# A change to a kernel

A Trainium2 kernel in Tile. Each change is traced through the code before it is run; then its result is given, and at the end why.

## The inputs

From the reference program:

~~~python
D_MODEL = 2048
BATCH = 1
SEQ = 1024
DEPTH = 1
D_MIX = D_MODEL
RET_HEAD_DIM = 128
RET_HEADS = (D_MIX // 2) // RET_HEAD_DIM
RET_WIDTH = RET_HEADS * RET_HEAD_DIM
RET_CHUNK = 128
RET_THETA = 10000.0
RET_DECAY_BASE = 5
GN_EPS = 1e-5
ATT_HEAD_DIM = 128
ATT_HEADS = (D_MIX - RET_WIDTH) // ATT_HEAD_DIM
ATT_KV_HEADS = 2
ATT_WIDTH = ATT_HEADS * ATT_HEAD_DIM
ATT_KV_WIDTH = ATT_KV_HEADS * ATT_HEAD_DIM
WINDOW = 128
ATT_BLOCK = 128
ROPE_THETA = 500000.0
ROPE_DIMS = ATT_HEAD_DIM // 4
NORM_EPS = 1e-6
MASK_VALUE = -1e30
D_IN_PROJ = 4 * RET_WIDTH + 2 * ATT_WIDTH + 2 * ATT_KV_WIDTH
kernel_name = "hybrid_retention_window_gqa_block"
_drawn_inputs = setup_inputs
def setup_inputs(seed: int = 0) -> dict:
    key = jax.random.key(seed)
    ks = jax.random.split(key, 10)
    x = jax.random.normal(ks[0], (BATCH, SEQ, D_MODEL), jnp.float32)
    w_in = jax.random.normal(ks[1], (DEPTH, D_MODEL, D_IN_PROJ), jnp.float32) * (D_MODEL ** -0.5)
    w_out = jax.random.normal(ks[2], (DEPTH, D_MIX, D_MODEL), jnp.float32) * (D_MIX ** -0.5)
    norm_w = 1.0 + 0.01 * jax.random.normal(ks[3], (DEPTH, D_MODEL), jnp.float32)
    exps = RET_DECAY_BASE + jnp.arange(RET_HEADS, dtype=jnp.float32)
    base_logit = jnp.log(2.0 ** exps - 1.0)
    decay_fwd = base_logit[None] + 0.01 * jax.random.normal(ks[4], (DEPTH, RET_HEADS), jnp.float32)
    decay_bwd = base_logit[None] + 0.01 * jax.random.normal(ks[5], (DEPTH, RET_HEADS), jnp.float32)
    gn_w = 1.0 + 0.01 * jax.random.normal(ks[6], (DEPTH, RET_WIDTH), jnp.float32)
    gn_b = 0.01 * jax.random.normal(ks[7], (DEPTH, RET_WIDTH), jnp.float32)
    sink = jax.random.normal(ks[8], (DEPTH, ATT_HEADS), jnp.float32)
    final_norm_w = 1.0 + 0.01 * jax.random.normal(ks[9], (D_MODEL,), jnp.float32)
    return {"x": x, "w_in": w_in, "w_out": w_out, "norm_w": norm_w,
            "decay_fwd": decay_fwd, "decay_bwd": decay_bwd, "gn_w": gn_w, "gn_b": gn_b,
            "sink": sink, "final_norm_w": final_norm_w}
def setup_inputs(seed=0):
    import zlib
    import numpy as np
    out = dict(_drawn_inputs(seed))
    spreads = {}
    factors = {'norm_w': 7.269, 'gn_w': 8.0, 'gn_b': 8.0, 'sink': 8.0, 'final_norm_w': 5.569}
    for name, (base, spread) in spreads.items():
        noise = np.random.default_rng([zlib.crc32(name.encode()), seed]).standard_normal(out[name].shape)
        drawn = base * np.exp(spread * noise) if base else spread * noise
        out[name] = __import__('jax').numpy.asarray(drawn.astype(out[name].dtype))
    for name, factor in factors.items():
        out[name] = (out[name] * factor).astype(out[name].dtype)
    return out
~~~

## The kernel

This version passes the check below. Parts that the changes do not touch are left out, as marked.

~~~python
from collections import deque
from contextlib import ExitStack
import concourse.bass as bass
import concourse.tile as tile
from concourse import mybir
from concourse.masks import make_identity
from concourse._compat import with_exitstack
F32 = mybir.dt.float32
F32R = mybir.dt.float32r
BF16 = mybir.dt.bfloat16
AF = mybir.ActivationFunctionType
ALU = mybir.AluOpType
AX = mybir.AxisListType
PSUM = bass.MemoryType.PSUM
DRAM = bass.MemoryType.DRAM
P = 128
S = 1024
D = 2048
KT = D // P
NT = S // P
HALF = 512
RH = 8
AH = 8
KVH = 2
GN_EPS = 1e-5
NORM_EPS = 1e-6
SCALE = float(P) ** -0.5
M = 4
PRODUCTS = (1, 2, 6, 5, 7, 3, 4)
ON_X = (1, 6, 7, 4)
BLOCKS = {
# ... lines 32 to 34 left out
T_RQ, T_RK, T_RV, T_RG, T_AQ, T_AK, T_AV, T_AG = 0, 8, 16, 24, 32, 40, 42, 44
EARLY = ("akv", "aq0", "aq1", "rk0", "rq0")
LATE = ("rv0", "rk1", "rq1", "rv1")
GATES = ("ag0", "ag1", "rg0", "rg1")
PHASES = ((0, EARLY), (1, EARLY + LATE), (0, LATE + GATES), (1, GATES))
AHEAD = 2
ORDERED = {getattr(mybir.EngineType, n) for n in ("PE", "SP", "Pool", "Activation", "DVE")}
# ... lines 42 to 48 left out
):
    nc = tc.nc
    x, w_in, w_out, out = x[0], w_in[0], w_out[0], out[0]
    const = ctx.enter_context(tc.tile_pool(name="const", bufs=1))
    dram = ctx.enter_context(tc.tile_pool(name="dram", bufs=1, space=DRAM))
    psp = ctx.enter_context(tc.tile_pool(name="psp", bufs=4, space=PSUM))
    def right(name):
        return tc.tile_pool(name=name, bufs=1, reuse_waits="tile", side="right")
    def pj():
        return psp.tile([P, HALF], F32, name="pj", tag="pj", bufs=4)
    def ax():
        return psp.tile([P, HALF], F32, name="ax", tag="ax", bufs=4)
    def low(dst, src, high):
        nc.vector.tensor_tensor(out=dst, in0=src, in1=high.bitcast(F32), op=ALU.subtract)
    def split(dst_h, dst_l, src):
        nc.scalar.copy(out=dst_h, in_=src)
        low(dst_l, src, dst_h)
    def add(dst, a, b):
        nc.vector.tensor_tensor(out=dst, in0=a, in1=b, op=ALU.add)
    def sub(dst, a, b):
        nc.vector.tensor_tensor(out=dst, in0=a, in1=b, op=ALU.subtract)
    def mm3(po, aH, aL, bH, bL, first=True, last=True, **kw):
        nc.tensor.matmul(po, aH, bH, start=first, stop=False, **kw)
        nc.tensor.matmul(po, aH, bL, start=False, stop=False, **kw)
        nc.tensor.matmul(po, aL, bH, start=False, stop=last, **kw)
    def blk(i, n=1):
        return slice(i * P, (i + n) * P)
    def half(i):
        return slice(i * HALF, (i + 1) * HALF)
    def chunks(t):
        return t.rearrange("p (c e) -> p c e", e=P)
    ctx.enter_context(tc.manual_schedule(engines={mybir.EngineType.PE, mybir.EngineType.SP, mybir.EngineType.Pool}))
    jobs = []
    def start(job):
        if next(job, True) is None:
            jobs.append(job)
    def tick():
        jobs[:] = [j for j in jobs if next(j, True) is None]
    def idle(n):
        for _ in range(n):
            yield
    def together(*parts):
        parts = list(parts)
        while parts:
            parts = [p for p in parts if next(p, True) is None]
            yield
    pr = [dram.tile([P, S], F32, name=f"pr{i}") for i in range(52)]
    mix = [dram.tile([P, S], F32, name=f"mix{i}") for i in range(KT)]
    kept = [{i: dram.tile([P, 2, M, HALF], F32R, name=f"kept{k}_{i}") for i in PRODUCTS} for k in range(2)]
    ident = const.tile([P, P], F32, name="ident")
    make_identity(nc, ident)
    vec_t = const.tile([P, KT + 2 * RH], F32, name="vec_t")
    nw, gw, gb = vec_t[:, 0:KT], vec_t[:, KT:KT + RH], vec_t[:, KT + RH:]
    rms = const.tile([P, NT], F32, name="rms")
    neg_half = const.tile([P, NT], F32, name="neg_half")
    nc.vector.memset(neg_half, -0.5)
    combp = ctx.enter_context(tc.tile_pool(name="comb", bufs=1))
    wp = ctx.enter_context(tc.tile_pool(name="wp", bufs=1))
    w_v = w_in.rearrange("(k p) c -> p k c", p=P)
    def comb_tile(i):
        return combp.tile([P, 2, M, HALF], F32R, name=f"c{i}", tag=f"c{i}")
    def ct():
        return wp.tile([P, HALF], F32, name="ct", tag="ct", bufs=8)
    def operand(src, k0=0, k1=M):
        wH, wL = (wp.tile([P, M, 2 * P], F32R, name=n, tag=n, bufs=AHEAD) for n in ("wH", "wL"))
        split(wH[:, k0:k1], wL[:, k0:k1], src[:, k0:k1])
        return wH, wL
    def quarter(part, b, n, k):
        t = wp.tile([P, M, 2 * P], F32, name=f"a{n}{k}", tag=f"a{n}{k}")
        k0, c0 = (2 * part + k - 1) * M, BLOCKS[b] + 2 * P * (n - 1)
        nc.sync.dma_start(out=t, in_=w_v[:, k0:k0 + M, c0:c0 + 2 * P])
        return t
    QUARTERS = ((1, 1), (1, 2), (2, 1), (2, 2))
    units = [(part, b) for part, blocks in PHASES for b in blocks]
    w_next = {}
    def operands():
        for u in range(len(units)):
# ... lines 126 to 139 left out
            def then(n, k):
                if u + 1 < len(units):
                    w_next[n, k] = quarter(*units[u + 1], n, k)
                else:
                    place_free(n, k)
# ... lines 145 to 147 left out
            s2 = wp.tile([P, M, 2 * P], F32, name="s2", tag="s2")
# ... lines 149 to 167 left out
        def sums():
            t1, t2 = tmp(), tmp()
            sub(t1, b12, b11)
            sub(t2, b22, t1)
            t.update({5: t1, 6: t2, 4: t2})
        def put(i):
            if i == 7:
                sub(b12, b22, b12)
            if i == 4:
                sub(t[4], b21, t[4])
            split(*sink(i), t[i])
# ... lines 179 to 182 left out
    def flush():
        for first, dst, t in stores:
            if first:
                nc.sync.dma_start(out=dst, in_=t)
            else:
                nc.gpsimd.dma_start(out=dst, in_=t, accum_op=ALU.add)
        stores.clear()
    def evict(b, i, a, bank, held):
        def store(n, m, t):
            stores.append((b not in seen, pr[BLOCKS[b] // P + 2 * n + a][:, half(m)], t))
# ... lines 193 to 203 left out
    ops, ready = operands(), deque()
    unscaled = []
    def prepare():
        if (op := next(ops, None)) is not None:
            ready.append(op)
    def first_block(b, of):
        ops_, t = {}, 0
        for m, order in ((0, QUARTERS), (1, QUARTERS[2:] + QUARTERS[:2])):
# ... lines 212 to 233 left out
    def project(on_done, on_free):
        for p, (part, blocks) in enumerate(PHASES):
            for b in blocks:
# ... lines 237 to 239 left out
                X, Y = [pj(), pj()], [pj(), pj()]
                held = {}
                for i in PRODUCTS:
# ... lines 243 to 245 left out
                    for k in range(M):
                        if k == M - 1:
                            flush()
                        for a in range(2):
                            w = blk(a)
                            mm3(bank[a], wH[:, k, w], wL[:, k, w], c[:, 0, k], c[:, 1, k],
                                k == 0 and i in (1, 2, 5), k == M - 1, skip_group_check=True)
# ... lines 253 to 262 left out
    PART = D // 2
    stp_ = ExitStack()
    st = stp_.enter_context(right("st"))
    src0 = st.tile([P, 2, M, S], F32, name="src", tag="src")
    xh = {}
    for i, of in ((7, [(t, 0) for t in range(4)]), (5, [(t, 1) for t in range(4)]), (6, [(4, 0), (4, 1), (5, 0), (5, 1)]),
                  (4, [(6, 0), (6, 1), (7, 0), (7, 1)])):
        xs = combp.tile([P, 4, PART], F32, name="xt", tag=f"c{i}")
        xh.update({of[j]: xs[:, j] for j in range(4)})
    junk = combp.tile([P, 2, PART], BF16, name="junk", tag="c3")
    def load_x(t, i, q=None):
        c = slice(0, PART) if q is None else half(q)
        nc.sync.dma_start(out=xh[t, i][:, c], in_=x[blk(t), i * PART:(i + 1) * PART][:, c])
    sums_of = {}
    def squares(t, i, act, q=None):
        if t not in sums_of:
            sums_of[t] = st.tile([P, 3], F32, name="ss", bufs=8)
        ss, c = sums_of[t], slice(0, PART) if q is None else half(q)
        to = 2 if i == 1 else q or 0
        if act:
            nc.scalar.activation(out=junk[:, 0, c], in_=xh[t, i][:, c], func=AF.Square, accum_out=ss[:, to:to + 1])
        else:
            nc.vector.tensor_tensor_reduce(out=junk[:, 1, c], in0=xh[t, i][:, c], in1=xh[t, i][:, c], scale=1.0, scalar=0.0,
                                           op0=ALU.mult, op1=ALU.add, accum_out=ss[:, to:to + 1])
        if i == 1:
            rs = rms[:, t:t + 1]
            if t < 4:
                nc.vector.tensor_tensor(out=ss[:, 0:1], in0=ss[:, 0:1], in1=ss[:, 1:2], op=ALU.add)
            nc.vector.scalar_tensor_tensor(out=rs, in0=ss[:, 0:1], scalar=D * NORM_EPS, in1=ss[:, 2:3], op0=ALU.add, op1=ALU.add)
            nc.gpsimd.tensor_tensor(out=rs, in0=rs, in1=neg_half[:, 0:1], op=ALU.pow)
    def scale_x(t):
        nc.vector.tensor_scalar(out=xh[t, 0], in0=xh[t, 0], scalar1=rms[:, t:t + 1], scalar2=None, op0=ALU.mult)
    def turn(dst, parts, k):
        pt = ax()
        for i, part in enumerate(parts):
            nc.tensor.transpose(pt[:, blk(i)], part, ident)
        nc.scalar.activation(out=dst, in_=pt, func=AF.Copy, scale=nw[:, k:k + 1])
    def turn_x(m, k):
        turn(src0[:, k // M, k % M, half(m)], [xh[4 * m + i, 0][:, blk(k)] for i in range(4)], k)
    def keep(part):
        for i in PRODUCTS:
            for hl in range(2):
                assert held_part[i] == part
                nc.sync.dma_start(out=kept[part][i][:, hl].bitcast(F32), in_=comb[i][:, hl].bitcast(F32))
                yield from idle(6 if part == 0 else 12)
        kept_parts.add(part)
    held_part, kept_parts = {}, set()
    parts = [[], []]
    def parts_of(part, src):
        parts[part] += [combine(*(src[:, s, 2 * j:2 * j + 2, half(m)] for s in range(2) for m in range(2)),
                                lambda: st.tile([P, 2, HALF], F32, name="tt", bufs=4),
                                lambda i, j=j: tuple(comb[i][:, hl, 2 * j:2 * j + 2] for hl in range(2))) for j in range(2)]
    def hold(i, part):
        comb[i] = comb_tile(i)
        held_part[i] = part
    def second_part():
        x2 = x[:, PART:].rearrange("s (h c) -> s h c", h=2)
        src = None
        for j in range(2):
            for m in range(2):
                xp = []
                for t in range(4 * m, 4 * m + 4):
                    xp.append(st.tile([P, 2, 2 * P], F32, name="xp", bufs=4))
                    nc.sync.dma_start(out=xp[-1], in_=x2[blk(t), :, 2 * P * j:2 * P * (j + 1)])
                yield from idle(10)
                for i in range(4):
                    nc.vector.tensor_scalar(out=xp[i], in0=xp[i], scalar1=rms[:, 4 * m + i:4 * m + i + 1], scalar2=None, op0=ALU.mult)
                yield from idle(3)
                if src is None:
                    src = st.tile([P, 2, M, S], F32, name="src", tag="src")
                for s in range(2):
                    for i in range(2):
                        turn(src[:, s, 2 * j + i, half(m)], [xp[t][:, s, blk(i)] for t in range(4)], (2 + s) * M + 2 * j + i)
                        yield
        parts_of(1, src)
# ... lines 338 to 340 left out
    vec = st.tile([KT + 2 * RH, P], F32, name="vec")
    all_manual = ExitStack()
    all_manual.enter_context(tc.manual_schedule(engines=ORDERED))
    for r0, n, of in ((0, KT, norm_w), (KT, RH, gn_w), (KT + RH, RH, gn_b)):
        nc.scalar.dma_start(out=vec[r0:r0 + n, :], in_=of[0].rearrange("(k p) -> k p", p=P))
    for t in range(4):
        load_x(t, 0, 0)
    w_next[1, 1] = quarter(*units[0], 1, 1)
    for t in range(4):
        load_x(t, 0, 1)
    w_next[1, 2] = quarter(*units[0], 1, 2)
    for t in range(4, NT):
        for i in range(2):
            load_x(t, i)
        if t in (5, 7):
            w_next[2, t // 2 - 1] = quarter(*units[0], 2, t // 2 - 1)
    for t in range(4):
        load_x(t, 1)
    def rotate(pool, table, sets):
        for m in range(2):
            cs = [pool.tile([P, HALF], F32, name=f"rt{k}") for k in range(2)]
            for k in range(2):
                nc.sync.dma_start(out=cs[k], in_=table[:, k, half(m)])
            for of in sets:
                ts = [pool.tile([P, HALF], F32, name=f"rx{k}") for k in range(2)]
                for t, runs in zip(ts, of):
                    n = runs[0][2]
                    for i, (c, r, _) in enumerate(runs):
                        nc.sync.dma_start(out=t[i * n:(i + 1) * n], in_=pr[c][r:r + n, half(m)])
                yield from idle(5)
                n = of[0][0][2]
                u = slice(0, n * len(of[0]))
                for t, f in zip(ts, cs):
                    nc.vector.tensor_tensor(out=t[u], in0=t[u], in1=f[u], op=ALU.mult)
                yield
                add(ts[0][u], ts[0][u], ts[1][u])
                yield from idle(2)
                for i, (c, r, _) in enumerate(of[0]):
                    nc.sync.dma_start(out=pr[c][r:r + n, half(m)], in_=ts[0][i * n:(i + 1) * n])
                yield
    def rotate_att(pool, *sets):
        return rotate(pool, rot_a, [([(c, 0, 32) for c in tiles], [(c, r, 16) for c in tiles for r in (16, 0)]) for tiles in sets])
    def transposed(src):
        for b in range(2):
            pt = ax()
            for t in range(4):
                nc.tensor.transpose(pt[:, blk(t)], src[:, blk(b * 4 + t)], ident)
            yield b, pt
# ... lines 389 to 391 left out
    def needs(*blocks):
        while not all(b in done for b in blocks):
            yield
        while clock[0] < max(since[b] for b in blocks) + 8:
            yield
    def attention():
        with right("att") as att:
            bnd = att.tile([P, 3 * P], F32, name="bnd")
            nc.sync.dma_start(out=bnd, in_=band)
            snk = att.tile([P, AH], F32, name="snk")
            nc.sync.dma_start(out=snk, in_=sink.to_broadcast([P, AH]))
            kv = {}
            def fetch(n, c):
                kv[n] = att.tile([P, S], F32, name="ld", bufs=2)
                nc.sync.dma_start(out=kv[n], in_=pr[c])
            def take_k():
                kv["k"] = kH, kL = [att.tile([P, S], F32R, name="k" + c) for c in "HL"]
                split(kH, kL, kv["ldk"])
            def take_v():
                kv["v"] = vH, vL = [att.tile([P, NT, P], F32R, name="v" + c) for c in "HL"]
                for b, pt in transposed(kv["ldv"]):
                    split(vH[:, 4 * b:4 * b + 4], vL[:, 4 * b:4 * b + 4], chunks(pt))
                    yield
            def heads(i):
                q = att.tile([P, 2, S], F32, name="q")
# ... lines 417 to 420 left out
                def window(n):
                    return max(n - 1, 0), min(n + 2, NT)
                def queries(n):
                    st["q", n] = qH, qL = [att.tile([P, 2, P], F32R, name="qb" + c, bufs=2) for c in "HL"]
                    split(qH, qL, q[:, :, blk(n)])
                def scores(n):
# ... lines 427 to 430 left out
                    for h in range(2):
                        sp = ax()
                        mm3(sp[:, 0:w], qH[:, h], qL[:, h], kH[:, lo * P:hi * P], kL[:, lo * P:hi * P])
                        st["s", n, h] = s = att.tile([P, 3 * P + 1], F32, name="s", bufs=4)
                        sink_h = snk[:, i + h:i + h + 1]
                        nm = att.tile([P, 1], F32, name="nm", bufs=4)
# ... lines 437 to 440 left out
                        den = att.tile([P, 1], F32, name="den", bufs=4)
# ... lines 442 to 444 left out
                def turn(n):
                    lo, hi = window(n)
                    st["p", n] = pH, pL = [att.tile([P, 3, 2, P], F32R, name="p" + c) for c in "HL"]
                    for h in range(2):
                        s, pt = st.pop(("s", n, h)), ax()
                        for j in range(hi - lo):
                            nc.tensor.transpose(pt[:, blk(j)], s[:, blk(j)], ident)
                        split(pH[:, 0:hi - lo, h], pL[:, 0:hi - lo, h], chunks(pt[:, 0:(hi - lo) * P]))
# ... lines 453 to 489 left out
            def later():
                yield from needs("aq1")
                yield from rotate_att(att, range(T_AQ + 4, T_AQ + 8))
# ... lines 493 to 505 left out
    lg, qd, kd, cd = (const.tile([P, H2], F32, name=n) for n in ("lg", "qd", "kd", "cd"))
    def decays():
        passing = wp.tile([P, 4 * H2 + 5], F32, name="passing", tag="ct", bufs=8)
# ... lines 509 to 533 left out
        nc.scalar.activation(out=kd[:, 0:RH], in_=lg[:, 0:RH], func=AF.Exp, scale=stp[:, 2:3])
        nc.scalar.activation(out=kd[:, RH:H2], in_=lg[:, RH:H2], func=AF.Exp, scale=stp[:, 3:4])
        nc.scalar.activation(out=cd, in_=lg, func=AF.Exp, scale=stp[:, 4:5])
        nc.vector.tensor_scalar(out=kd, in0=kd, scalar1=SCALE, scalar2=None, op0=ALU.mult)
    def retention():
        with right("ret") as ret:
            df = ret.tile([P, P], F32, name="df")
            db = ret.tile([P, P], F32, name="db")
# ... lines 542 to 545 left out
            rot = ret.tile([P, 2, S], F32, name="rot")
            HP = P // 2
            def fetch(name, c, h):
                t = ret.tile([P, S], F32, name=name, tag=name)
                nc.sync.dma_start(out=t, in_=pr[c + h])
                beside = []
                def pair(i):
                    beside.append(ret.tile([P, 2 * P], F32, name="rx", bufs=4))
                    for r in (0, HP):
                        nc.sync.dma_start(out=beside[i][r:r + HP], in_=pr[c + h][HP - r:P - r, blk(2 * i, 2)])
                for i in range(4):
                    pair(i)
                yield from idle(7)
                for i in range(4):
                    u, b = t[:, blk(2 * i, 2)], beside[i]
                    nc.vector.tensor_tensor(out=u, in0=u, in1=rot[:, 0, blk(2 * i, 2)], op=ALU.mult)
                    nc.vector.tensor_tensor(out=b, in0=b, in1=rot[:, 1, blk(2 * i, 2)], op=ALU.mult)
# ... lines 563 to 565 left out
            def fetch_v(h):
                yield from needs("rv" + str(h // 4))
                t = ret.tile([P, S], F32, name="vT", tag="vdq")
                nc.sync.dma_start(out=t, in_=pr[T_RV + h])
                yield from idle(5)
                vs[h] = t
            def next_of(name, c, h):
                if h < RH:
                    yield from idle(2)
                    yield from needs(("rk" if c == T_RK else "rq") + str(h // 4))
                    yield from fetch(name, c, h)
            def head(h):
                dT = ret.tile([P, P], F32, name="dT", tag="dT")
                nc.vector.tensor_scalar(out=dT, in0=df, scalar1=lg[:, h:h + 1], scalar2=None, op0=ALU.mult)
                nc.vector.scalar_tensor_tensor(out=dT, in0=db, scalar=lg[:, RH + h:RH + h + 1], in1=dT, op0=ALU.mult, op1=ALU.add)
                nc.scalar.activation(out=dT, in_=dT, func=AF.Exp)
                nc.vector.tensor_scalar(out=dT, in0=dT, scalar1=SCALE, scalar2=None, op0=ALU.mult)
# ... lines 583 to 587 left out
                for b in range(2):
# ... lines 589 to 593 left out
                    sd = ret.tile([P, 4, P], F32, name="sd", tag="sd", bufs=2)
# ... lines 595 to 599 left out
                v = ret.tile([P, NT, P], F32, name="v_tok")
# ... lines 601 to 605 left out
                k_tok = ret.tile([P, NT, P], F32, name="k_tok", tag="y")
# ... lines 607 to 610 left out
                vd = ret.tile([P, NT, 2, P], F32, name="vd", tag="vdq")
# ... lines 612 to 614 left out
                sH, sL = (ret.tile([P, 2 * NT - 2, P], F32R, name="s" + c) for c in "HL")
                prev = None
                def outer(i0):
                    kvp = ax()
                    todo = []
                    for i in range(i0, min(i0 + 2, NT - 1)):
                        for d in range(2):
                            c, to = (NT - 1 - i, NT - 2 - i) if d else (i, i + 1)
                            p = kvp[:, blk(len(todo))]
                            nc.tensor.matmul(p, k_tok[:, c], vd[:, c, d], start=True, stop=True)
                            todo.append((i, d, to, p))
                    return todo
                ahead = outer(0)
                yield
                for i0 in range(2, NT + 2, 2):
                    todo, ahead = ahead, (outer(i0) if i0 < NT else None)
                    for i, d, to, p in todo:
                        if d == 0:
                            cur = ret.tile([P, 2, P], F32, name="st", bufs=2)
# ... lines 634 to 642 left out
                qhl = ret.tile([P, 2, S], F32R, name="qhl", tag="vdq")
# ... lines 644 to 646 left out
                y = ret.tile([P, NT, P], F32, name="y", tag="y")
                bn = ret.tile([P, NT, 6], F32, name="bn")
                mv = ret.tile([P, NT, 2], F32, name="mv")
                yield from idle(2)
                def cross(c0):
                    cr = ax().rearrange("p (c d e) -> p c d e", d=2, e=P)
                    for t in range(2):
# ... lines 654 to 664 left out
                def inner(b):
                    yi = ax()
                    for t in range(4):
                        nc.tensor.matmul(yi[:, blk(t)], sds[b][:, t], v[:, 4 * b + t], start=True, stop=True)
                    nc.scalar.copy(out=y[:, 4 * b:4 * b + 4], in_=chunks(yi))
                    yield
# ... lines 671 to 678 left out
            def normed(h, y, bn, mv):
# ... lines 680 to 684 left out
                rs = ret.tile([P, NT], F32, name="rstd")
# ... lines 686 to 721 left out
    def advance():
        clock[0] += 1
        if clock[0] == 33:
            all_manual.close()
        tick()
    parts_of(0, src0)
    quarters = {}
    def turn_and_split(s, k, t):
        turn_x(1, s * M + k)
        split(t[:, 0, k], t[:, 1, k], src0[:, s, k, half(1)])
    def from_bank(s, k, pt):
        t, w = comb[s + 1], nw[:, s * M + k:s * M + k + 1]
        nc.scalar.activation(out=t[:, 0, k], in_=pt, func=AF.Copy, scale=w)
        nc.vector.scalar_tensor_tensor(out=t[:, 1, k], in0=pt, scalar=w, in1=t[:, 0, k].bitcast(F32), op0=ALU.mult, op1=ALU.subtract)
    def keep_bank(s, k, pt):
        to, w = src0[:, s, k, half(0)], nw[:, s * M + k:s * M + k + 1]
        if k % 2:
            nc.scalar.activation(out=to, in_=pt, func=AF.Copy, scale=w)
        else:
            nc.vector.tensor_scalar(out=to, in0=pt, scalar1=w, scalar2=None, op0=ALU.mult)
    def rest_of_first():
        yield
        for k in range(M):
            yield
            pt = ax()
            for t in range(4):
                nc.tensor.transpose(pt[:, blk(t)], xh[t, 0][:, blk(M + k)], ident)
            from_bank(1, k, pt)
            keep_bank(1, k, pt)
            squares(k, 0, k % 2 == 0, 1)
    def sums_of_x():
        at = {5: (4, 4), 6: (5, 5), 9: (6, 6), 11: (7, 7), 14: (0, 1), 16: (2, 3)}
        scaled = {7: 4, 9: 5, 11: 6, 12: 7}
        for n in range(1, 17):
            yield
            if n in at:
                a, b = at[n]
                if a > 3:
                    squares(a, 0, True)
                    squares(a, 1, False)
                else:
                    squares(a, 1, True)
                    squares(b, 1, False)
            if n in scaled:
                scale_x(scaled[n])
    def scale_first():
        factors, rows = ct(), ct()
        nc.vector.tensor_copy(out=chunks(factors), in_=rms[:, 0:4].rearrange("p (t o) -> p t o", o=1).broadcast_to([P, 4, P]))
        yield from idle(2)
        pt = ax()
        for t in range(4):
            nc.tensor.transpose(pt[:, blk(t)], factors[:, blk(t)], ident)
        nc.scalar.copy(out=rows, in_=pt)
        yield
        def scale(t):
            nc.vector.tensor_tensor(out=t, in0=t, in1=rows, op=ALU.mult)
        for s in range(2):
            for k in range(M):
                scale(src0[:, s, k, half(0)])
                if k % 2:
                    yield
        yield from idle(31 - clock[0])
        for first, dst, e in unscaled:
            scale(e)
            stores.append((first, dst, e))
            yield
    def rest_of_x():
        yield from idle(15)
        b12 = combp.tile([P, 2, M, HALF], F32R, name="b12", tag="c7")
        for s in range(2):
            if s == 1:
                hold(3, 0)
            t = comb[3] if s else b12
            quarters[s + 1, 1] = t[:, 0], t[:, 1]
            for k in range(M):
                turn_and_split(s, k, t)
                if (s, k) == (0, 2):
                    start(scale_first())
                yield
        yield from idle(23 - clock[0])
        for i in (1, 2):
            for _, put in parts[0]:
                put(i)
                yield
        yield from idle(31 - clock[0])
        for sums, _ in parts[0]:
            sums()
            yield
        for i in (6, 5, 7, 4):
            hold(i, 0)
            yield from idle({6: 31, 5: 37, 7: 42, 4: 48}[i] - clock[0])
            for _, put in parts[0]:
                put(i)
                yield
        start(keep(0))
        start(second_part())
        yield from idle(60)
        start(decays())
    pts = [ax() for k in range(M)]
    idling = pj()
    def turn_ident(n):
        for _ in range(n):
            nc.tensor.matmul(idling[:, 0:P], ident, ident, start=True, stop=True)
    for i in (1, 2):
        hold(i, 0)
        quarters[i, 0] = comb[i][:, 0], comb[i][:, 1]
    turn_ident(8)
    for t in range(4):
        squares(t, 0, t < 2, 0)
        for k in range(M):
            nc.tensor.transpose(pts[k][:, blk(t)], xh[t, 0][:, blk(k)], ident)
        if t == 1:
            pv = pj()
            nc.tensor.transpose(pv[:, 0:KT + 2 * RH], vec, ident[0:KT + 2 * RH, 0:KT + 2 * RH])
            nc.scalar.copy(out=vec_t, in_=pv[:, 0:KT + 2 * RH])
            nc.vector.tensor_scalar(out=nw, in0=nw, scalar1=D ** 0.5, scalar2=None, op0=ALU.mult)
    turn_ident(3)
    for k in range(M):
        from_bank(0, k, pts[k])
        if k < 2:
            prepare()
    for k in range(M):
        keep_bank(0, k, pts[k])
    for job in (rest_of_first(), rest_of_x(), sums_of_x()):
        start(job)
    to_load = deque()
    def reload(part):
        yield
        while to_load:
            i = to_load.popleft()
            for hl in range(2):
                nc.sync.dma_start(out=comb[i][:, hl].bitcast(F32), in_=kept[part][i][:, hl].bitcast(F32))
                yield from idle(3)
# ... lines 855 to 872 left out
    def on_done(p, b):
        if b in done:
            since.setdefault(b, clock[0])
        if p == 1 and b == "akv":
            start(attention())
        if p == 2 and b == "rq1":
            start(residual())
    GROUPS = D // HALF
    OUT = ((0, 0), (0, 1), (1, 0), (1, 1))
    res = [dram.tile([P, D], F32, name=f"res{t}") for t in range(NT)]
# ... lines 883 to 887 left out
    def residual():
        for t in range(NT):
            nc.sync.dma_start(out=res[t], in_=x[blk(t)])
            yield from idle(12)
    PLACES = {(1, 1): (("wp", "a21"), ("wp", "a11")), (1, 2): (("wo", "r0"), ("wo", "r1")),
              (2, 1): (("wp", "a12"), ("wp", "s2")), (2, 2): (("wp", "a22"), ("wo", "r2"))}
    wo_next = {q: [None, None] for q in QUARTERS}
    def half_quarter(u, n, k, j, place):
        part, pair = OUT[u]
        pool, tag = place[j]
        t = pools[pool].tile([P, 2, HALF], F32, name=tag, tag=tag)
        k0 = (RH if part == 0 else 0) + (k - 1) * M + 2 * j
        nc.sync.dma_start(out=t, in_=wo_v[:, k0:k0 + 2, half(2 * pair + n - 1)])
        return t
    def place_free(n, k):
        for q, j in {(2, 1): (((1, 1), 0),), (1, 1): (((1, 1), 1),), (1, 2): (((2, 1), 0), ((2, 1), 1)), (2, 2): (((2, 2), 0),)}[n, k]:
            wo_next[q][j] = half_quarter(0, *q, j, PLACES[q])
    def wide(src):
        wH, wL = (wp.tile([P, 2, HALF], F32R, name=n, tag=n, bufs=AHEAD) for n in ("wH", "wL"))
        split(wH, wL, src)
        return wH, wL
    def out_operands():
        at = dict(PLACES)
        for u in range(len(OUT)):
            a11, a12, a21, a22 = (list(wo_next[q]) for q in QUARTERS)
            def then(n, k, j, place):
                if u + 1 < len(OUT):
                    wo_next[n, k][j] = half_quarter(u + 1, n, k, j, place)
# ... lines 916 to 925 left out
            if u == len(OUT) - 1:
                again = combp.tile([P, 2, 2, HALF], F32, name="again", tag="c1")
# ... lines 928 to 937 left out
                final = combp.tile([P, 2, 2, 2, HALF], F32R, name="final", tag="c1")
# ... lines 939 to 955 left out
            for j in range(2):
                op = wide(a12[j])
                then(2, 1, j, at[1, 2])
                yield op
            for j in range(2):
                op = wide(a21[j])
                then(2, 2, j, at[2, 1])
                yield op
            at = {(1, 1): at[1, 1], (1, 2): at[2, 2], (2, 1): at[1, 2], (2, 2): at[2, 1]}
    def all_operands(first):
        yield from first
        yield from out_operands()
    ops = all_operands(ops)
    pools["wp"] = wp
    placed = set()
    def gating():
        pools["wo"] = wo = wo_.enter_context(right("wo"))
        for j in range(2):
            wo_next[1, 2][j] = half_quarter(0, 1, 2, j, PLACES[1, 2])
        wo_next[2, 2][1] = half_quarter(0, 2, 2, 1, PLACES[2, 2])
        sty = sty_.enter_context(right("sty"))
        def operand_tiles(part, gates):
            yield from needs(gates[0])
            src = sty.tile([P, 2, M, S], F32, name="ysrc", tag="ysrc")
            tt = [sty.tile([P, 2, HALF], F32, name="yt", tag=f"yt{j}") for j in range(2)]
            places = [t.rearrange("p a b -> p (a b)") for t in tt] + [wo.tile([P, S], F32, name="g", tag="g")]
            todo, mixed = deque(), []
            def mix_in():
                d, g = todo.popleft()
                nc.scalar.activation(out=g, in_=g, func=AF.Silu)
                nc.vector.tensor_tensor(out=d, in0=d, in1=g, op=ALU.mult)
                mixed.append(d)
            def gate():
                for s in range(2):
                    yield from needs(gates[s])
                    for i in range(s * M, (s + 1) * M):
                        t = (RH if part == 0 else 0) + i
                        d, g = src[:, s, i % M], places[i % 3]
                        nc.scalar.dma_start(out=d, in_=mix[t])
                        nc.scalar.dma_start(out=g, in_=pr[T_RG + t if t < RH else T_AG + t - RH])
                        todo.append((d, g))
                        yield
                        if len(todo) == 3:
                            mix_in()
                        yield from idle(3 if part == 0 else 5)
                while todo:
                    yield from idle(3)
                    mix_in()
            def put(i, j):
                b11, b12, b21, b22 = (src[:, s, 2 * j:2 * j + 2, half(m)] for s in range(2) for m in range(2))
                if i == 6:
                    sub(b11, b12, b11)
                    sub(tt[j], b22, b11)
                if i == 7:
                    sub(b12, b22, b12)
                if i == 4:
                    sub(tt[j], b21, tt[j])
                split(*(comb[i][:, hl, 2 * j:2 * j + 2] for hl in range(2)), {1: b11, 2: b21, 6: tt[j], 5: b11, 7: b12, 3: b22, 4: tt[j]}[i])
            def puts():
                for i in PRODUCTS:
                    while i not in free or len(mixed) < (M if i == 1 else 2 * M):
                        yield
                    for j in range(2):
                        put(i, j)
                        yield
                    placed.add((part, i))
            yield from together(gate(), puts())
# ... lines 1023 to 1027 left out
        pools["fw"] = fw = op.tile([P, D], F32, name="fw")
        pools["ssq"] = op.tile([P, NT, GROUPS], F32, name="ssq")
# ... lines 1030 to 1033 left out
    rt, rows_a, part = {}, {}, {}
    def prefill(u, n, m):
        for t in range(M):
            if (n, m) == (1, 1):
                e = ct()
            else:
                e = pools["op"].tile([P, HALF], F32, name="r", tag=f"r{n}{m}{t}")
            rt[u, n, m, t] = e
            nc.sync.dma_start(out=e, in_=res[4 * (m - 1) + t][:, half(2 * OUT[u][1] + n - 1)])
    at_now, later = [0], []
    def after(steps, what, *args):
        later.append((at_now[0] + steps, what, args))
        later.sort(key=lambda e: e[0])
    def due(every=False):
        while later and (every or later[0][0] <= at_now[0]):
            _, what, args = later.pop(0)
            what(*args)
    def summed(u, n, m, t):
# ... lines 1052 to 1055 left out
        junk = op.tile([P, HALF], BF16, name="junk", bufs=1)
        if whole:
            rs = op.tile([P, 1], F32, name="rs", bufs=4)
# ... lines 1059 to 1072 left out
    def weighted(r, tt, g, last):
        op, fw, ssq = (pools[n] for n in ("op", "fw", "ssq"))
        nc.vector.tensor_tensor(out=r, in0=r, in1=fw[:, half(g)], op=ALU.mult)
        if last:
            part[tt] = op.tile([P, 1], F32, name="part", bufs=8)
            nc.vector.tensor_reduce(out=part[tt], in_=ssq[:, tt, 0:3], axis=AX.X, op=ALU.add)
            nc.vector.tensor_scalar(out=part[tt], in0=part[tt], scalar1=D * NORM_EPS, scalar2=None, op0=ALU.add)
    def finish(rs, r, r1, tt, g):
        g1 = 4 * OUT[3][1] + 1 - g
        fw, row = pools["fw"], rows_a[tt]
        nc.vector.scalar_tensor_tensor(out=row[:, half(g)], in0=r, scalar=rs, in1=fw[:, half(g)], op0=ALU.mult, op1=ALU.mult)
        nc.vector.tensor_scalar(out=row[:, half(g1)], in0=r1, scalar1=rs, scalar2=None, op0=ALU.mult)
        nc.scalar.mul(row[:, PAIR0], row[:, PAIR0], rs)
        if tt == NT - 1:
            nc.scalar.dma_start(out=out[blk(tt), PAIR0], in_=row[:, PAIR0])
            nc.sync.dma_start(out=out[blk(tt), D // 2:], in_=row[:, D // 2:])
        else:
            nc.sync.dma_start(out=out[blk(tt)], in_=row)
    PAIR0 = slice(0, D // 2)
    FIRST_OF = {2: 1, 7: 5, 3: 6}
    LAST = ((1,), (2,), (6,), (7,), (4,), (5, 3))
    ENDS = {False: (2, 7, 3, 4), True: (2, 4, 5, 3)}
    TO = {1: (1, 1), 2: (1, 1), 6: (1, 2), 3: (1, 2), 5: (2, 2), 7: (2, 2), 4: (2, 1)}
# ... lines 1096 to 1113 left out
    for u in range(len(OUT)):
        X, Y = ([b() for t in range(M)] for b in ((ax, pj) if u % 2 == 0 else (pj, ax)))
# ... lines 1116 to 1118 left out
        for group in LAST if u == 3 else [(i,) for i in PRODUCTS]:
# ... lines 1120 to 1154 left out
            if u == 3 and i in (2, 6, 7, 4):
                ra = combp.tile([P, 2, D], F32, name="ra", tag=f"c{i}")
# ... lines 1157 to 1162 left out
def _tables():
    import numpy as np
    f32 = np.float32
    def angles(half, theta):
        inv = (np.float64(theta) ** (-np.arange(half) / half)).astype(f32)
        a = (inv[:, None] * np.arange(S, dtype=f32)[None, :]).astype(np.float64)
        return np.cos(a).astype(f32), np.sin(a).astype(f32)
    def rotation(half, theta):
        c, s = angles(half, theta)
        t = np.stack([np.concatenate([c, c]), np.concatenate([-s, s])], 1)
        return np.tile(t, (P // (2 * half), 1, 1))
# ... lines 1174 to 1184 left out
_INS = ["x", "w_in", "w_out", "norm_w", "decay_fwd", "decay_bwd", "gn_w", "gn_b", "sink", "final_norm_w"]
_OUTS = [((1, S, D), "float32")]
def kernel(**inputs):
# ... lines 1188 to 1196 left out
    for name, v in given.items():
        a = _np.ascontiguousarray(v)
        arrays[f"in_{name}_dram"] = a
        args.append(nc.dram_tensor(f"in_{name}_dram", a.shape, _mybir.dt.from_np(a.dtype), kind="ExternalInput").ap())
    for i, (shape, dtype) in enumerate(_OUTS):
        dt = _mybir.dt.from_np(_np.dtype(dtype))
        args.append(nc.dram_tensor(f"out_{i}_dram", shape, dt, kind="ExternalOutput").ap())
# ... lines 1204 to 1208 left out
~~~

## The check

Each version is built for the chip and then run in the instruction-level simulator with its race detector on. The run must end, and the outputs must be finite and agree with the reference within bounds. A version can fail by a data race, a semaphore race, a deadlock, NaN or inf, wrong values, a read of memory that it has not written, or a refusal by the build. The simulator fills memory that was never written with NaN and refuses most reads of bytes that still belong to an earlier tile. Tile gives a tile its slot at its first write; tiles of one tag take their slots in the order in which the code first writes them, while other ready work may be reordered; a deadlock over slots is found when the kernel is built.

## Change 1, to the kernel above

~~~diff
--- before.py
+++ after.py
@@ -265,31 +265,30 @@
     st = stp_.enter_context(right("st"))
     src0 = st.tile([P, 2, M, S], F32, name="src", tag="src")
     xh = {}
+    xs = {}
     for i, of in ((7, [(t, 0) for t in range(4)]), (5, [(t, 1) for t in range(4)]), (6, [(4, 0), (4, 1), (5, 0), (5, 1)]),
                   (4, [(6, 0), (6, 1), (7, 0), (7, 1)])):
-        xs = combp.tile([P, 4, PART], F32, name="xt", tag=f"c{i}")
-        xh.update({of[j]: xs[:, j] for j in range(4)})
+        xs[i] = combp.tile([P, 4, PART], F32, name="xt", tag=f"c{i}")
+        xh.update({of[j]: xs[i][:, j] for j in range(4)})
     junk = combp.tile([P, 2, PART], BF16, name="junk", tag="c3")
-    def load_x(t, i, q=None):
-        c = slice(0, PART) if q is None else half(q)
-        nc.sync.dma_start(out=xh[t, i][:, c], in_=x[blk(t), i * PART:(i + 1) * PART][:, c])
-    sums_of = {}
+    def load_x(q, t):
+        q.dma_start(out=xh[t, 0][:, half(0)], in_=x[blk(t), half(0)])
+    def load_xs(dst, t, n, c):
+        nc.sync.dma_start(out=dst, in_=x[blk(t, n), c].rearrange("(t p) c -> p t c", p=P))
+    ssx = st.tile([P, 3, NT], F32, name="ssx")
     def squares(t, i, act, q=None):
-        if t not in sums_of:
-            sums_of[t] = st.tile([P, 3], F32, name="ss", bufs=8)
-        ss, c = sums_of[t], slice(0, PART) if q is None else half(q)
-        to = 2 if i == 1 else q or 0
+        c, to = slice(0, PART) if q is None else half(q), 2 if i == 1 else q or 0
         if act:
-            nc.scalar.activation(out=junk[:, 0, c], in_=xh[t, i][:, c], func=AF.Square, accum_out=ss[:, to:to + 1])
+            nc.scalar.activation(out=junk[:, 0, c], in_=xh[t, i][:, c], func=AF.Square, accum_out=ssx[:, to, t:t + 1])
         else:
             nc.vector.tensor_tensor_reduce(out=junk[:, 1, c], in0=xh[t, i][:, c], in1=xh[t, i][:, c], scale=1.0, scalar=0.0,
-                                           op0=ALU.mult, op1=ALU.add, accum_out=ss[:, to:to + 1])
-        if i == 1:
-            rs = rms[:, t:t + 1]
-            if t < 4:
-                nc.vector.tensor_tensor(out=ss[:, 0:1], in0=ss[:, 0:1], in1=ss[:, 1:2], op=ALU.add)
-            nc.vector.scalar_tensor_tensor(out=rs, in0=ss[:, 0:1], scalar=D * NORM_EPS, in1=ss[:, 2:3], op0=ALU.add, op1=ALU.add)
-            nc.gpsimd.tensor_tensor(out=rs, in0=rs, in1=neg_half[:, 0:1], op=ALU.pow)
+                                           op0=ALU.mult, op1=ALU.add, accum_out=ssx[:, to, t:t + 1])
+    def factors_of(a, b):
+        rs, ss = rms[:, a:b], ssx[:, :, a:b]
+        if a < 4:
+            add(ss[:, 0], ss[:, 0], ss[:, 1])
+        nc.vector.scalar_tensor_tensor(out=rs, in0=ss[:, 0], scalar=D * NORM_EPS, in1=ss[:, 2], op0=ALU.add, op1=ALU.add)
+        nc.gpsimd.tensor_tensor(out=rs, in0=rs, in1=neg_half[:, a:b], op=ALU.pow)
     def scale_x(t):
         nc.vector.tensor_scalar(out=xh[t, 0], in0=xh[t, 0], scalar1=rms[:, t:t + 1], scalar2=None, op0=ALU.mult)
     def turn(dst, parts, k):
@@ -341,21 +340,30 @@
     vec = st.tile([KT + 2 * RH, P], F32, name="vec")
     all_manual = ExitStack()
     all_manual.enter_context(tc.manual_schedule(engines=ORDERED))
+    load_x(nc.sync, 0)
+    load_x(nc.scalar, 1)
+    a11 = w_next[1, 1] = wp.tile([P, M, 2 * P], F32, name="a11", tag="a11")
+    def half_of_a11(k0):
+        c0 = BLOCKS[units[0][1]]
+        nc.sync.dma_start(out=a11[:, k0:k0 + 2], in_=w_v[:, k0:k0 + 2, c0:c0 + 2 * P])
+    half_of_a11(0)
     for r0, n, of in ((0, KT, norm_w), (KT, RH, gn_w), (KT + RH, RH, gn_b)):
         nc.scalar.dma_start(out=vec[r0:r0 + n, :], in_=of[0].rearrange("(k p) -> k p", p=P))
-    for t in range(4):
-        load_x(t, 0, 0)
-    w_next[1, 1] = quarter(*units[0], 1, 1)
-    for t in range(4):
-        load_x(t, 0, 1)
+    load_x(nc.sync, 2)
+    load_x(nc.scalar, 3)
+    half_of_a11(2)
+    load_xs(xs[7][:, :, half(1)], 0, 4, half(1))
     w_next[1, 2] = quarter(*units[0], 1, 2)
-    for t in range(4, NT):
-        for i in range(2):
-            load_x(t, i)
-        if t in (5, 7):
-            w_next[2, t // 2 - 1] = quarter(*units[0], 2, t // 2 - 1)
-    for t in range(4):
-        load_x(t, 1)
+    def load_row(t):
+        nc.sync.dma_start(out=xs[6 if t < 6 else 4][:, t % 2 * 2:t % 2 * 2 + 2].rearrange("p a b -> p (a b)"), in_=x[blk(t)])
+    load_row(4)
+    w_next[2, 1] = quarter(*units[0], 2, 1)
+    load_row(5)
+    w_next[2, 2] = quarter(*units[0], 2, 2)
+    load_row(6)
+    load_row(7)
+    for t in (0, 2):
+        load_xs(xs[5][:, t:t + 2], t, 2, slice(PART, D))
     def rotate(pool, table, sets):
         for m in range(2):
             cs = [pool.tile([P, HALF], F32, name=f"rt{k}") for k in range(2)]
@@ -550,16 +558,17 @@
                 nc.sync.dma_start(out=t, in_=pr[c + h])
                 beside = []
                 def pair(i):
-                    beside.append(ret.tile([P, 2 * P], F32, name="rx", bufs=4))
+                    beside.append(ret.tile([P, HALF], F32, name="rx", bufs=2))
                     for r in (0, HP):
-                        nc.sync.dma_start(out=beside[i][r:r + HP], in_=pr[c + h][HP - r:P - r, blk(2 * i, 2)])
-                for i in range(4):
+                        nc.sync.dma_start(out=beside[i][r:r + HP], in_=pr[c + h][HP - r:P - r, half(i)])
+                for i in range(2):
                     pair(i)
                 yield from idle(7)
-                for i in range(4):
-                    u, b = t[:, blk(2 * i, 2)], beside[i]
-                    nc.vector.tensor_tensor(out=u, in0=u, in1=rot[:, 0, blk(2 * i, 2)], op=ALU.mult)
-                    nc.vector.tensor_tensor(out=b, in0=b, in1=rot[:, 1, blk(2 * i, 2)], op=ALU.mult)
+                for i in range(2):
+                    u, b = t[:, half(i)], beside[i]
+                    nc.vector.tensor_tensor(out=u, in0=u, in1=rot[:, 0, half(i)], op=ALU.mult)
+                    yield
+                    nc.vector.tensor_tensor(out=b, in0=b, in1=rot[:, 1, half(i)], op=ALU.mult)
                     add(u, u, b)
                     yield
                 kq[name, h] = t
@@ -750,10 +759,13 @@
             keep_bank(1, k, pt)
             squares(k, 0, k % 2 == 0, 1)
     def sums_of_x():
-        at = {5: (4, 4), 6: (5, 5), 9: (6, 6), 11: (7, 7), 14: (0, 1), 16: (2, 3)}
-        scaled = {7: 4, 9: 5, 11: 6, 12: 7}
-        for n in range(1, 17):
+        at = {5: (4, 4), 7: (5, 5), 9: (6, 6), 11: (7, 7), 14: (0, 1), 16: (2, 3)}
+        ready = {8: (4, 6), 12: (6, 8), 17: (0, 4)}
+        scaled = {9: 4, 10: 5, 13: 6, 14: 7}
+        for n in range(1, 18):
             yield
+            if n in scaled:
+                scale_x(scaled[n])
             if n in at:
                 a, b = at[n]
                 if a > 3:
@@ -762,8 +774,8 @@
                 else:
                     squares(a, 1, True)
                     squares(b, 1, False)
-            if n in scaled:
-                scale_x(scaled[n])
+            if n in ready:
+                factors_of(*ready[n])
     def scale_first():
         factors, rows = ct(), ct()
         nc.vector.tensor_copy(out=chunks(factors), in_=rms[:, 0:4].rearrange("p (t o) -> p t o", o=1).broadcast_to([P, 4, P]))
@@ -826,22 +838,25 @@
         hold(i, 0)
         quarters[i, 0] = comb[i][:, 0], comb[i][:, 1]
     turn_ident(8)
+    pv = pj()
+    nc.tensor.transpose(pv[:, 0:KT + 2 * RH], vec, ident[0:KT + 2 * RH, 0:KT + 2 * RH])
+    nc.scalar.copy(out=vec_t, in_=pv[:, 0:KT + 2 * RH])
+    nc.vector.tensor_scalar(out=nw, in0=nw, scalar1=D ** 0.5, scalar2=None, op0=ALU.mult)
     for t in range(4):
-        squares(t, 0, t < 2, 0)
+        if t < 2:
+            squares(t, 0, t == 0, 0)
         for k in range(M):
             nc.tensor.transpose(pts[k][:, blk(t)], xh[t, 0][:, blk(k)], ident)
-        if t == 1:
-            pv = pj()
-            nc.tensor.transpose(pv[:, 0:KT + 2 * RH], vec, ident[0:KT + 2 * RH, 0:KT + 2 * RH])
-            nc.scalar.copy(out=vec_t, in_=pv[:, 0:KT + 2 * RH])
-            nc.vector.tensor_scalar(out=nw, in0=nw, scalar1=D ** 0.5, scalar2=None, op0=ALU.mult)
-    turn_ident(3)
+        turn_ident(2)
+    prepare()
     for k in range(M):
         from_bank(0, k, pts[k])
-        if k < 2:
+        if k == 1:
             prepare()
     for k in range(M):
         keep_bank(0, k, pts[k])
+    for t in (2, 3):
+        squares(t, 0, t == 2, 0)
     for job in (rest_of_first(), rest_of_x(), sums_of_x()):
         start(job)
     to_load = deque()
@@ -970,9 +985,13 @@
     placed = set()
     def gating():
         pools["wo"] = wo = wo_.enter_context(right("wo"))
-        for j in range(2):
-            wo_next[1, 2][j] = half_quarter(0, 1, 2, j, PLACES[1, 2])
-        wo_next[2, 2][1] = half_quarter(0, 2, 2, 1, PLACES[2, 2])
+        def first_of_out():
+            yield from idle(30)
+            for j in range(2):
+                wo_next[1, 2][j] = half_quarter(0, 1, 2, j, PLACES[1, 2])
+                yield from idle(4)
+            wo_next[2, 2][1] = half_quarter(0, 2, 2, 1, PLACES[2, 2])
+        start(first_of_out())
         sty = sty_.enter_context(right("sty"))
         def operand_tiles(part, gates):
             yield from needs(gates[0])
@@ -997,7 +1016,7 @@
                         yield
                         if len(todo) == 3:
                             mix_in()
-                        yield from idle(3 if part == 0 else 5)
+                        yield from idle(4 if part == 0 else 5)
                 while todo:
                     yield from idle(3)
                     mix_in()
~~~

### Trace

1. Hunks in order.
 - Loads: `xs` becomes a dict. `load_x` takes a queue, and `load_xs` and `load_row` merge loads. The eight `ss` tiles become one `ssx` [P,3,NT] in `st`. `squares` no longer makes `rms`; the new `factors_of(a, b)` does.
 - Start order: the `a11` load is split in two, and rows are loaded whole.
 - `fetch`: `rx` goes from four [P,256] buffers to two [P,512], with an extra `yield` per trip.
 - `sums_of_x`: new tables `at`, `ready` and `scaled`, and the loop runs to n = 17.
 - Opening PE sequence: `pv` moves up, `turn_ident(2)` follows each t, `prepare` moves, and `squares` for t = 2, 3 comes later.
 - `gating`: the three `wo` loads move into the job `first_of_out`. One idle goes from 3 to 4.

2. Do the merged loads cover what is read, with equal shapes?
 - `xs[7][:, :, half(1)]` is [128,4,512]; the source `x[blk(0, 4), half(1)]` becomes [128,4,512] after the rearrange.
 - `load_row(4)` writes `xs[6][:, 0:2]` as [128,2048], holding (4,0) and (4,1). `load_row(5)` writes 2:4. Rows 6 and 7 do the same in `xs[4]`, matching `of`.
 - `xs[5][:, 0:2]` and `[:, 2:4]` take rows 0-1 and 2-3 of columns 1024 to 2047.
 - The four `load_x` calls supply the first halves of `xs[7]`.
 Every `xh` piece is loaded before its first reader in program order.

3. Is `a11` the same data? `quarter(0, b, 1, 1)` has k0 = 0 and c0 = `BLOCKS[b]`. The halves take k 0:2 and 2:4 at that c0, both issued before the first `prepare()`. The set matches.

4. Are the `ssx` columns right? For t < 4, q = 0 writes row 0, q = 1 writes row 1 and i = 1 writes row 2. For t >= 4, row 0 and row 2 are written. `factors_of` reads row 1 only if a < 4. Operands are [P,b-a] fp32 in SBUF, legal for VectorE and GpSimd, and `neg_half[:, a:b]` was set by the memset. The columns hold, given that `factors_of` follows its squares.

5. Does it follow them? `start` runs a job to its first yield, so the body for n runs in tick n.
 - Tick 5 has squares of t = 4, and tick 7 of t = 5. Tick 8 makes `factors_of(4, 6)`, and ticks 9 and 10 scale 4 and 5.
 - Tick 9 has squares of 6, and tick 11 of 7. Tick 12 makes `factors_of(6, 8)`, and ticks 13 and 14 scale 6 and 7.
 - Tick 14 has second-half squares of 0 and 1, and tick 16 of 2 and 3.
 - Tick 17 makes `factors_of(0, 4)`, where `rms[:, 0:4]` is first written. Before the change its last columns were written in tick 16.
 `turn_x(1, ...)` needs rows 4 to 7 from tick 15 on, and those are scaled by tick 14.

6. Who reads `rms[:, 0:4]`, and when? `scale_first` begins with `nc.vector.tensor_copy(out=chunks(factors), in_=rms[:, 0:4]...)`, before any yield, so the read is issued inside `start(scale_first())`. That call sits in `rest_of_x` at `(s, k) == (0, 2)`.
 - `yield from idle(15)` yields 15 times: the first in `start`, then ticks 1 to 14. Tick 15 passes it and does (0,0). Tick 16 does (0,1). Tick 17 does (0,2) and starts `scale_first`.
 - So read and write fall in the same tick, and the order inside the tick decides.

7. Which job goes first in tick 17? The jobs are started by `for job in (rest_of_first(), rest_of_x(), sums_of_x())`, and `tick` walks `jobs` in list order. `rest_of_x` precedes `sums_of_x`, whether or not `rest_of_first` has ended. Thus the copy is traced first, and the body n = 17, with `factors_of(0, 4)`, afterwards.

8. Could scheduling put the write first anyway? Tile takes dependencies from program order, so the later write to `rms[:, 0:4]` is a write after a read and must wait. DVE and Pool are also in `ORDERED` until clock 33. The read cannot see the factors.

9. What does the read return? `rms` is a `const` tile with one buffer, and only columns 4 to 7 have been written by then (ticks 8 and 12). No printed line writes columns 0 to 3 earlier: the only writer of `rms` is `factors_of`. Those bytes are fresh, so the simulator's NaN fill is copied into `factors`, transposed against `ident`, copied to `rows`, and multiplied into `src0[..., half(0)]` and the unscaled stores. NaN appears on the copy itself. The tile already has its slot from the column 4 write, and these bytes are not another tile's, so the refusal of stale bytes does not apply.

10. Remaining places.
 - PSUM: `idling`, `pv` and later `pj` tiles fit four slots; `pts` takes the four `ax`. `vec_t` is written before `from_bank` reads `nw`.
 - Late squares of t = 2, 3 read `xh[t, 0]`, which is still unscaled and held until `b12` takes tag `c7` in tick 15.
 - `junk` is last used in tick 16, and `hold(3, 0)` comes in tick 19.
 - `rx` keeps 4096 bytes per partition, both tiles are filled before use, and the yields still total four.
 - `first_of_out` delays `wo_next[1, 2]` and `[2, 2][1]` by 29 or more ticks. The readers in `out_operands` take `list(wo_next[q])`, but where `gating` starts is in left-out lines, so this stays undecided.

11. Forecast. The `rms[:, 0:4]` read one job ahead of its write is certain on every schedule and comes early in the run. The cause is an unwritten read (G is its near neighbour), but by the simulator's fill it should surface as NaN on the way. The `first_of_out` timing is only possible and unseen. No race or space fault was found before it.

Verdict before the run: it produces NaN or inf (chance of passing: 4 in 100).

### Result

The version read memory that it had not written, or went out of bounds.

~~~text
RuntimeError: Attempt to read data for sbuf tensor rms_153 (id: 8) accessed memory that's uninitialized
~~~

## Trying a fix

Steps 6, 7 and 9 found it: `rms_153` is `rms`, and the uninitialized bytes are columns 0 to 3, copied by `scale_first` before `factors_of(0, 4)`. Tick 16 already holds their last squares, so the `ready` entry 17 belongs at 16, one tick before the reader.

~~~diff
--- before.py
+++ after.py
@@ -761,5 +761,5 @@
     def sums_of_x():
         at = {5: (4, 4), 7: (5, 5), 9: (6, 6), 11: (7, 7), 14: (0, 1), 16: (2, 3)}
-        ready = {8: (4, 6), 12: (6, 8), 17: (0, 4)}
+        ready = {8: (4, 6), 12: (6, 8), 16: (0, 4)}
         scaled = {9: 4, 10: 5, 13: 6, 14: 7}
         for n in range(1, 18):
~~~

In body 16 the squares of tiles 2 and 3 come first and `factors_of(0, 4)` last, so all twelve `ssx` values it reads exist. The copy follows in tick 17 and waits for the Pool write. No tile or byte is added, and body 17 becomes empty. The remaining risk is a fault that this early stop hid, chiefly the delayed `first_of_out` loads or the `rx` slots, both tied to left-out lines; neither looks likely. Chance of passing: 86 in 100.

The patched version passed the check.

The run confirms the move: with `16: (0, 4)` the columns are written a tick before the copy, and the check passes; the patched version was not run on a chip. The patch cures the fault, and the copy waits only for the write whose data it needs. It gives up only the change's one-tick delay of `factors_of(0, 4)`. Starting `scale_first` a tick later would also put the read after the write. The forecast's view of `first_of_out` and `rx` rested partly on left-out lines; no run tested those hunks alone.

## Why change 1 failed

The deciding rule is program order: a write traced after a read cannot supply it, even within one tick. That order comes from the code, the refusal from the message. In the earlier kernel the last squares, in tick 16, also made `rms`, one tick before the copy, and that protected these lines.

A chip would be harmed (not run): the copy would take whatever those bytes hold, and `scale` would multiply that into the first half of `src0`.

The trace in hindsight. The forecast was right about the cause but not about the report. Steps 6 and 7 decided it; their counts hold on recount. Step 9 is false in "the simulator's NaN fill is copied into `factors`" and "NaN appears on the copy itself": the message shows that the read itself was refused, so no NaN was passed on. Step 11 repeats this with "it should surface as NaN on the way". The doubt of step 10 over `first_of_out`, which rested on left-out lines, applies to the patched version too, and that version passes the check.

To carry over. When a change delays a write in a tick-driven job list, count the tick of every reader and, where the ticks are equal, check which job comes first in the list.
